# A change to a kernel

A Trainium2 kernel in raw Bass. Each change is traced through the code before it is run; then its result is given, and at the end why.

## The inputs

From the reference program:

~~~python
D_MODEL = 1024
BATCH = 1
SEQ = 256
DEPTH = 1
HEAD_DIM = 64
A_HEADS = 8
DIL_PATTERNS = ((128, 1), (512, 4), (2048, 16))
DIL_BLOCK = 128
B_HEADS = 8
B_KV_HEADS = 2
B_GROUP = B_HEADS // B_KV_HEADS
CMP_LEN = 32
CMP_STRIDE = 16
CMP_HIDDEN = 128
SEL_BLOCK = 64
SEL_TOPN = 16
SEL_Q_CHUNK = 64
CMP_OVERLAP = (1.0, 2.0, 2.0, 2.0, 1.0)
WIN_LEN = 512
WIN_BLOCK = 128
N_BRANCH = 3
REL_BUCKETS = 32
REL_MAX_DIST = 2048
N_HEADS_TOTAL = A_HEADS + B_HEADS
FFN_HIDDEN = ((-(-8 * D_MODEL // 3)) + 255) // 256 * 256
RMS_EPS = 1e-6
A_WIDTH = A_HEADS * HEAD_DIM
B_WIDTH = B_HEADS * HEAD_DIM
KV_WIDTH = B_KV_HEADS * HEAD_DIM
GATE_WIDTH = B_HEADS * N_BRANCH
IN_SPLITS = (A_WIDTH, A_WIDTH, A_WIDTH, B_WIDTH, KV_WIDTH, KV_WIDTH, KV_WIDTH, KV_WIDTH, KV_WIDTH, KV_WIDTH, GATE_WIDTH)
IN_WIDTH = sum(IN_SPLITS)
SCALE = HEAD_DIM ** -0.5
DEPTH_2 = 2
GRID_W = 64
CTX_LEN = 256
ATT_HEADS = 8
ATT_HEAD_DIM = 64
ATT_QK_DIM = ATT_HEADS * 2 * ATT_HEAD_DIM
Q_BLOCK = 128
def setup_inputs(seed=0):
    out = dict(first_inputs(seed))
    for name, value in second_inputs(seed + 1).items():
        if name != "x":
            out[name + "_2"] = value
    return out
def setup_inputs(seed=0):
    import zlib
    import numpy as np
    out = dict(_drawn_inputs(seed))
    spreads = {}
    factors = {'norm1_g': 6.628,
     'rel_bias': 3.438,
     'cmp_k_b1': 8.0,
     'cmp_v_b1': 8.0,
     'norm2_g': 3.781,
     'norm_f_g': 2.703,
     'norm_mix_g_2': 3.022,
     'conv_b_2': 8.0,
     'ssd_d_2': 8.0,
     'ssd_norm_g_2': 5.019,
     'lambda_q1_2': 3.237,
     'lambda_k1_2': 8.0,
     'lambda_q2_2': 6.235,
     'lambda_k2_2': 7.09,
     'attn_subln_g_2': 6.591}
    for name, (base, spread) in spreads.items():
        noise = np.random.default_rng([zlib.crc32(name.encode()), seed]).standard_normal(out[name].shape)
        drawn = base * np.exp(spread * noise) if base else spread * noise
        out[name] = jnp.asarray(drawn.astype(out[name].dtype))
    for name, factor in factors.items():
        out[name] = (out[name] * factor).astype(out[name].dtype)
    return out
~~~

## The kernel

This version passes the check below. Parts that the changes do not touch are left out, as marked.

~~~python
import math
from contextlib import ExitStack
import numpy as np
import concourse.bass as bass
from concourse import mybir
S = 256
T = 512
D = 1024
P = 128
KC = D // P
HD = 64
NEG = -1.0e30
EPS = 1e-6
FFN1 = 2816
FC1 = FFN1 // P
FFC = 4 * D // P
NG = 8
DI = 2048
QKV = 1024
SSD_Z = 3 * QKV
SSD_X = SSD_Z + DI
SSD_B = SSD_X + DI
SSD_C = SSD_B + 1024
SSD_DT = SSD_C + 1024
GATE_A = SSD_DT + 64
GATE_S = GATE_A + D
SLOTS = 10
LINE = 383
C_ID, C_UP, C_LO, C_ONE, C_PERM = 0, 128, 256, 384, 512
C_COS, C_SIN, C_CMP, C_SEL = 640, 896, 1152, 1182
C_END = 1184
PARAM_ROWS = {
    "norm1_g": (0, 0), "norm2_g": (0, 8), "norm_f_g": (0, 16), "mix0": (0, 24), "mix1": (0, 32),
    "mlp0": (0, 40), "mlp1": (0, 48), "final": (0, 56), "ssdg0": (0, 64), "ssdg1": (0, 80),
    "c": (0, 96), "cctx": (0, 104), "subln0": (0, 112), "subln1": (0, 113), "kb1": (0, 114), "vb1": (0, 115),
    "ada0": (1, 0), "ada1": (1, 48),
    "cwA0": (2, 0), "cwB0": (3, 0), "cb0": (3, 64), "cwA1": (4, 0), "cwB1": (5, 0), "cb1": (5, 64),
}
PARAM_SIZE = [116, 96, 96, 96, 96, 96]
PHASES = ["mix", "wout1", "norm2", "ffn1", "down1", "normf1"]
for _l in range(2):
    PHASES += [f"{n}{_l}" for n in ("ada", "mixnorm", "ssd", "att", "merge", "wout2", "mlpnorm", "f1", "f2")]
PHASES += ["normend", "out"]
NORMS = ["norm2", "normf1", "mixnorm0", "mlpnorm0", "mixnorm1", "mlpnorm1", "normend"]
ADA = {"ffn1": (0, 0, 8), "down1": (0, 8, 4), "f10": (1, 0, 8), "f20": (1, 8, 4)}
FWD = [2, 3, 0, 1]
BWD = [3, 2, 1, 0]
FRONT = ("x0", "x1", "B", "C", "z0", "z1")
YORDER = ([2, 3, 0, 1], [0, 1])
JOBS = ["A0", "B0", "A1", "B1", "A2", "B2", "A3", "B3"]
STEPS = [("A0", 1), ("A0", 0), ("C", 0), ("C", 1)]
for _j in JOBS[1:]:
    STEPS += ([(_j, 1), (_j, 0)] if _j[0] == "A" else
              [(_j, 1, "sel"), (_j, 1, "win"), (_j, 0, "sel"), (_j, 0, "win")])
FIRST = ("A0q", "A0k", "A0v", "par0", "pos")
FILL = {0: (("c0",), ("c1",)), 1: (("B01a", "B01b"), ("B23a", "B23b", "mlp", "Bka", "Bkb", "cmp")),
        2: (("Bva",), ("Bvb",)), 3: (("Bg",), ("A1q",)), 4: ((), ("A1k",)), 5: ((), ("A1v",)),
        6: (("h0",), ("h1",)), 7: (("h2",), ("h3",)), 8: ((), ("A2q",)), 9: ((), ("A2k",)), 10: ((), ("A2v",)),
        11: (("h4",), ("h5",)), 12: (("h6",), ("h7",)), 13: (("par1",), ("par2",)), 14: ((), ("A3q",)),
        15: ((), ("A3k",)), 16: ((), ("A3v",)), 17: ((), ("par3",)), 18: ((), ("par4",)), 19: ((), ("par5",))}
PIECES = list(FIRST) + [x for k in sorted(FILL) for part in FILL[k] for x in part]
LAST_OF = {"A0k": "A0q", "A1k": "A1q", "A2k": "A2q", "A3k": "A3q", "B01b": "B01a", "B23b": "B23a", "Bkb": "Bka", "Bvb": "Bva"}
def state_parts(l):
    parts = []
    for i, ch in enumerate(YORDER[l]):
        for d, order in enumerate((FWD, BWD)):
            if order.index(ch):
                parts.append((i, d, order.index(ch)))
    return parts
def t5_buckets(dist):
    large = 16 + (np.log(np.maximum(dist, 1).astype(np.float32) / np.float32(16))
                  / math.log(2048 / 16) * 16).astype(np.int32)
    return np.where(dist < 16, dist, np.minimum(large, 31))
def constants():
    c = np.zeros((P, C_END), np.float32)
    p = np.arange(P)
    c[:, C_ID:C_ID + P] = np.eye(P)
    c[:, C_UP:C_UP + P] = p[:, None] <= p[None]
# ... lines 79 to 99 left out
    lines = np.concatenate([np.tile(dilated, (8, 1)), np.tile(causal, (8, 1))]).astype(np.float32)
    return {"const": c, "onehot": hot, "lines": lines}
def span(at, n):
    return slice(at, at + n)
def chunked(w):
    return w.rearrange("(c p) n -> p c n", p=P)
def weight_tiles(a):
# ... lines 107 to 110 left out
    def col(key, w, at, n=P, k0=0, k1=KC):
        tiles.append((key, [((0, k1 - k0, 0, n), w[:, k0:k1, at:at + n])]))
    def two(key, w, at0, at1):
        tiles.append((key, [((0, KC, 0, 64), w[:, :, at0:at0 + 64]), ((0, KC, 64, 64), w[:, :, at1:at1 + 64])]))
    def ada(l, u):
        w = chunked(a["ada_w_2"][l])
        for j in range(4):
            tiles.append((("ada", l, u, j), [(None, w[:, 2 * j:2 * j + 2, 512 * u:512 * u + 512])]))
    for x in PIECES:
        if x[0] == "A":
            col(x, w1, int(x[1]) * P + 512 * "qkv".index(x[2]))
        elif x in ("c0", "c1"):
            two(x, w1, 2048 + 64 * int(x[1]), 2176 + 64 * int(x[1]))
        elif x in ("B01a", "B01b", "B23a", "B23b"):
            r = {"B01a": 0, "B01b": 1, "B23a": 2, "B23b": 3}[x]
            two(x, w1, 1536 + 64 * r, 1792 + 64 * r)
        elif x in ("Bka", "Bkb", "Bva", "Bvb"):
            col(x, w1, {"Bka": 2304, "Bkb": 2560, "Bva": 2432, "Bvb": 2688}[x])
        elif x == "Bg":
            col(x, w1, 2816, 24)
    half = [a["w_out"][0][512 + 256 * g:768 + 256 * g, :].rearrange("(c p) n -> p c n", p=64) for g in range(2)]
# ... lines 132 to 181 left out
def units_diff(layer):
    return [(h, qt, 0 if qt < 2 else S, T if qt < 2 else S) for h in range(8) for qt in range(2 if layer else 4)]
def build(nc, a, out):
    fp32 = mybir.dt.float32
    ALU = mybir.AluOpType
    ACT = mybir.ActivationFunctionType
    AX = mybir.AxisListType
# ... lines 189 to 196 left out
    cs_dram = nc.dram_tensor("cs_rows", [64, T], fp32, kind="Internal")
    line_dram = nc.dram_tensor("bias_lines", [16, LINE], fp32, kind="Internal")
    ctx = ExitStack()
    with ctx:
        def sb(name, shape):
            return ctx.enter_context(nc.sbuf_tensor(name, shape, fp32))
        def sem(name):
            return ctx.enter_context(nc.semaphore(name))
        hT = sb("hT", [P, KC, T])
        xnT = sb("xnT", [P, KC, T])
        W = sb("W", [P, SLOTS, KC, P])
        BIG = sb("BIG", [P, 16384])
        TMP = sb("TMP", [P, 13000])
# ... lines 210 to 218 left out
        PSA = ctx.enter_context(nc.psum_tensor("ps", [P, 8, 512], fp32))
        PS = [PSA[:, b, :] for b in range(8)]
# ... lines 221 to 223 left out
        ones = cst[:, C_ONE:C_ONE + P]
        def carve(region, *shapes):
            at, views = 0, []
            for shape in shapes:
                n = int(np.prod(shape))
                v = region[:, at:at + n]
                if len(shape) > 1:
                    names = "abcd"[:len(shape)]
                    v = v.rearrange(f"p ({' '.join(names)}) -> p {' '.join(names)}",
                                    **{x: k for x, k in zip(names[1:], shape[1:])})
                views.append(v)
                at += n
            assert at <= region.shape[1], (at, region.shape)
            return views
        mix1, biasraw, xin, w1c, rows, posrow, lamv, lamt = carve(
            BIG, (KC, S), (16, S), (4, D), (32, P), (6, P), (P,), (4, P), (4, HD))
        hid1, = carve(BIG, (FC1, S))
        (xw, qkA, vA, qB, kB, vB, SC, PT, blk, hidk, hidv, kcmp, vcmp, w2c, posT, gate1, cols, c8, Pc, PTc, onehot) = carve(
            TMP, (2, D), (2, 2, S), (2, 2, P), (4, S), (2, S), (2, 2, P), (3, 2, S), (2, T), (32, 2, 15), (2, 15),
            (2, 4, 32), (15,), (2, HD), (2, HD), (32,), (2, 24), (3, 6), (2, 4, 8), (2, 8, 32), (2, 2, P), (LINE,))
        ffs, = carve(TMP, (2, S))
        lines_c = TMP[0:16, 12100:12100 + LINE]
        lines_b = TMP[0:16, 12500:12500 + LINE]
        yz, attT, mT = carve(BIG, (16, T), (KC, T), (KC, T))
        csb, ec, zs = carve(BIG[:, 8192:], (4, 2, 4, P), (4, 4, P), (2, 2, T))
        hid2, = carve(BIG, (FFC, T))
        (tabs, ssq, xs, xc, xcd, cbm, btm, mt, H, ysq) = carve(
            TMP, (4, 4, 64), (T,), (4, T), (2, 4, S), (2, 2, S), (2, 4, P), (T,), (4, 4, P), (2, 3, S), (2, T))
        dtw = carve(BIG[:, 4096:], (T,), (T,), (T,), (T,), (T,), (T,), (4, HD), (T,))
        (qk, qkt, va, Pa, PTa, cola, otm, oss, junk) = carve(
            TMP[:, 1536:], (2, 2, T), (2, S), (2, 4, P), (2, 2, T), (2, T), (4, 8), (4, 8, P), (4, 8), (P,))
        mg, = carve(TMP[:, 1536:], (2, 2, T))
        fr, = carve(TMP[:, 1536:], (4, T))
        arow, = carve(TMP[:, 11000:], (2, T))
        ogt, = carve(TMP[:, 1536:], (2, D))
        slot_full = [sem(f"slot_full{s}") for s in range(SLOTS)]
        slot_used = [sem(f"slot_used{s}") for s in range(SLOTS)]
# ... lines 261 to 269 left out
        s_s0 = sem("mix_scores_first")
        s_sc, s_mx, s_ex, s_pn, s_tp, s_pt, s_pv, s_job = (
            sem(f"mix_{x}") for x in ("scores", "max", "exp", "prob", "probT", "probTs", "value", "kept"))
        line_ps, line_sb, line_out, bias_in = sem("line_ps"), sem("line_sb"), sem("line_out"), sem("bias_in")
        n_sq, n_sum, n_ms, n_rt, n_x = (sem(f"norm_{x}") for x in ("squares", "sum", "mean", "root", "scaled"))
        u_sc, u_mx, u_ex, u_pn, u_tp, u_pt, u_pv, u_out = (
            {k: sem(f"{k}_{x}") for k in ("att",)}
            for x in ("scores", "max", "exp", "prob", "probT", "probTs", "value", "kept_out"))
        kept = {k: sem(f"{k}_kept") for k in ("att",)}
        ada_kept, ada_cols, ada_added = sem("ada_rows_kept"), sem("ada_columns"), sem("ada_added")
# ... lines 280 to 300 left out
        ends = [x for x in PIECES if x not in LAST_OF.values()]
        by_act = [x for x in ends if x not in ("c0", "c1")]
        def on_bank(x):
            return ends.index(x) % 2
        def kept_of(x):
            return (p_added, int(x[1]) + 1) if x in ("c0", "c1") else (p_kept, by_act.index(x) + 1)
        def values_until(s):
            return sum(1 for u in STEPS[:s + 1] if u[0] != "C")
        def job_of(s):
            return JOBS.index(STEPS[s][0])
        def last_of_job(s):
            return STEPS[s][0] != "C" and (s + 1 == len(STEPS) or STEPS[s + 1][0] != STEPS[s][0])
        def begin(eng, ph):
            if phase_no[ph]:
                eng.wait_ge(phase_done, 3 * phase_no[ph])
        def end(eng):
            eng.drain()
            eng.sem_inc(phase_done, 1)
        def made(eng, key):
            n = number[key]
            eng.wait_ge(slot_used[n % SLOTS], n // SLOTS + 1)
        def flat(v):
            return v.rearrange("p a b -> p (a b)")
        def wide_slot(s):
            return flat(W[:, s, :, :]).rearrange("p (k n) -> p k n", n=512)
        def wide(l):
            return S if l else T
        def segments(n):
            return [(0, 0, S)] + ([(1, S, T)] if n == T else [])
        def tap(l, g, t, k):
            return prmT[:, 2 + 2 * l + k // 3, span(32 * (k % 3) + (2 * g, 2 * g + 1, g + 16, g + 24)[t], 1)]
        block = ctx.enter_context(nc.Block())
        @block.sync
        def _(sp):
            for t in range(2):
                sp.dma_start(xin[:, t, :], a["x"][0, t * P:(t + 1) * P, :]).then_inc(in_x[t], 16)
            for n, (key, parts) in enumerate(tiles):
# ... lines 338 to 340 left out
                for where, ap in parts:
                    if where is None:
                        dst = wide_slot(s)
                    else:
                        c0, k, col0, m = where[0:4]
                        rows_of = slice(0, P) if len(where) == 4 else span(where[4], 64)
                        dst = W[rows_of, s, c0:c0 + k, col0:col0 + m]
                    sp.dma_start(dst, ap).then_inc(slot_full[s], 16)
            for t in range(2):
# ... lines 350 to 353 left out
        def _(pool):
# ... lines 355 to 357 left out
            def row(name, src):
                g, r = PARAM_ROWS[name]
                n = src.shape[0]
                pool.dma_start(rows[r:r + n, g, :], src).then_inc(in_rows, 16)
            def vec(v):
                return v.rearrange("(r p) -> r p", p=P)
# ... lines 364 to 371 left out
            for l in range(2):
                row(f"mix{l}", vec(a["norm_mix_g_2"][l]))
                row(f"mlp{l}", vec(a["norm_mlp_g_2"][l]))
                row(f"ssdg{l}", vec(a["ssd_norm_g_2"][l]))
                row(f"subln{l}", vec(a["attn_subln_g_2"][l]))
# ... lines 377 to 392 left out
            for l in range(2):
                for d, x in enumerate("fb"):
                    pool.dma_start(small[32 * d:32 * d + 32, l:l + 1],
                                   a[f"dt_bias_{x}_2"][l].rearrange("(h o) -> h o", o=1)).then_inc(in_small, 16)
                    pool.dma_start(small[32 * d:32 * d + 32, 2 + l:3 + l],
                                   a[f"a_log_{x}_2"][l].rearrange("(h o) -> h o", o=1)).then_inc(in_small, 16)
            pool.dma_start(flat(dall), a["ssd_d_2"].rearrange("(o l) h -> o (l h)", o=1).to_broadcast([P, 64]))\
                .then_inc(in_small, 16)
            for k, x in enumerate(("q1", "k1", "q2", "k2")):
                pool.dma_start(lamv[:, k, :], a[f"lambda_{x}_2"].rearrange("(o l) d -> o (l d)", o=1)
                               .to_broadcast([P, P])).then_inc(in_small, 16)
            for l in range(2):
# ... lines 405 to 410 left out
                R = lambda x, n: pool.wait_ge(ssd[l, x], n)
                def broadcast(g, i):
                    ch = order[i]
                    if g:
                        R("mexp", 2 * (n_ch * (g - 1) + i) + 2)
                        R("eexp", len(parts) * (g - 1) + max(k for k, part in enumerate(parts) if part[0] == i) + 1)
                    for d in range(2):
                        pool.dma_start(csb[:, ch, d, :, :], bass.AP(
                            tensor=cs_dram, offset=(g * 4 + 32 * d) * T + ch * P, ap=[[0, P], [T, 4], [1, P]]))\
                            .then_inc(csb_in[ch], 16)
# ... lines 421 to 443 left out
        def _(act):
            A = nc.scalar.activation
            def copy(dst, src):
                return A(dst, src, ACT.Copy)
            def squares(name, n):
                k = NORMS.index(name)
                begin(act, name)
                for c in range(KC):
                    A(xnT[:, c, 0:n], hT[:, c, 0:n], ACT.Square).then_inc(n_sq, 1)
                act.wait_ge(n_ms, k + 1)
                A(rb[:, 0:n], rb[:, 0:n], ACT.Sqrt).then_inc(n_rt, 1)
            def shifted(name, l, which, n):
                squares(name, n)
                k = NORMS.index(name)
                for c in range(KC):
                    act.wait_ge(n_x, 8 * k + c + 1)
                    for m, lo, hi in segments(n):
                        A(xnT[:, c, lo:hi], xnT[:, c, lo:hi], ACT.Identity, bias=modc[:, l, 24 * which + c, m:m + 1])
                end(act)
# ... lines 463 to 470 left out
            act.wait_ge(g1_t, 1)
            copy(prmT[:, 0, 0:8], PS[6][:, 0:8]).then_inc(g1_e, 1)
            for t in range(2):
                act.wait_ge(x_ms[t], 1)
                A(small[:, 50 + t:51 + t], small[:, 50 + t:51 + t], ACT.Sqrt).then_inc(x_rt[t], 1)
            act.wait_ge(x_t[1], 1)
            for c in range(4, 8):
                A(xnT[:, c, 0:S], PS[c // 2][:, (c % 2) * S:(c % 2) * S + S], ACT.Copy,
                  scale=prmT[:, 0, c:c + 1]).then_inc(x_e[1], 1)
            def keep(x):
                act.wait_ge(p_done, ends.index(x) + 1)
                b = PS[on_bank(x)]
                if x[0] == "A" and x[2] == "k":
                    i = int(x[1])
                    if i >= 2:
                        act.wait_ge(s_sc, max(s for s, u in enumerate(STEPS) if u[0] == f"A{i - 2}") + 1)
                    last = copy(flat(qkA[:, i % 2, :, :]), b)
                elif x[0] == "A":
                    i = int(x[1])
                    if i >= 2:
                        act.wait_ge(s_pv, values_until(max(s for s, u in enumerate(STEPS) if u[0] == f"A{i - 2}")))
                    last = copy(flat(vA[:, i % 2, :, :]), b[:, 0:S])
                elif x in ("B01b", "B23b"):
                    last = copy(flat(qB[:, span(2 * (x == "B23b"), 2), :]), b)
                elif x == "Bkb":
                    last = copy(flat(kB), b)
                elif x == "Bvb":
                    last = copy(vB.rearrange("p b t c -> p (b t c)"), b)
                elif x == "Bg":
                    last = A(flat(gate1), b[:, 0:48], ACT.Sigmoid)
                elif x == "mlp":
                    kb, vb = (prmT[:, 0, span(PARAM_ROWS[n][1], 1)] for n in ("kb1", "vb1"))
                    A(flat(hidk), b[:, 0:30], ACT.Gelu_apprx_tanh, bias=kb)
                    act.wait_ge(set_z, 1)
                    last = A(hidv[:, :, :, 0:15], PS[5][:, 0:30].rearrange("p (g n) -> p g n", g=2).unsqueeze(2)
                             .to_broadcast([P, 2, 4, 15]), ACT.Gelu_apprx_tanh, bias=vb)
                elif x == "cmp":
                    copy(kcmp[:, :], b[:, 0:15])
                    last = copy(flat(vcmp), b[:, 32:32 + P])
                elif x[0] == "h":
                    last = copy(hT[:, int(x[1]), :], b)
                elif x == "par0":
                    last = copy(prmT[:, 0, 8:PARAM_SIZE[0]], b[:, 8:PARAM_SIZE[0]])
                elif x == "pos":
                    last = copy(posT[:, :], b[:, 0:32])
                else:
                    g = int(x[3])
                    last = copy(prmT[:, g, 0:PARAM_SIZE[g]], b[:, 0:PARAM_SIZE[g]])
                last.then_inc(p_kept, 1)
            def fill(s, part):
                for x in FILL.get(s, ((), ()))[part]:
                    if x in by_act:
                        keep(x)
            def turned(s):
                u = STEPS[s]
                act.wait_ge(s_tp, s + 1)
                if u[0] == "C":
                    last = copy(PTc[:, :, u[1], :], PS[5][:, 0:S].rearrange("p (g q) -> p g q", g=2))
                else:
                    if s >= 2:
                        act.wait_ge(s_pv, values_until(s - 2))
                    n = 2 * P * (u[1] + 1)
                    last = copy(PT[:, s % 2, 0:n], PS[5][:, 0:n])
                last.then_inc(s_pt, 1)
            for x in FIRST:
                if x in by_act:
                    keep(x)
            for s in range(len(STEPS) + 2):
                if s < len(STEPS):
                    u = STEPS[s]
                    act.wait_ge(s_mx, s + 1)
                    c = cols[:, s % 3, :]
# ... lines 543 to 577 left out
            for l in range(2):
# ... lines 579 to 587 left out
                R = lambda x, n: act.wait_ge(ssd[l, x], n)
                def wide_of(t):
                    return T if t < 3 else n_tok
                def center(g, t):
                    made(act, ("ssd", l, g, FRONT[t]))
                    if g:
                        R("tr", 3 * g)
                        if t < 2:
                            R("skip", 2 * (g - 1) + t + 1)
                        if t == 3:
                            R("ec", len(parts) * g)
                    n = wide_of(t)
                    A(xs[:, t, 0:n], PS[t % 2][:, 0:n], ACT.Copy, scale=tap(l, g, t, 2)).then_inc(ssd[l, "center"], 1)
                def activated(g, t):
                    R("conv", 4 * g + t + 1)
                    n = wide_of(t)
                    A(xs[:, t, 0:n], xs[:, t, 0:n], ACT.Silu, bias=tap(l, g, t, 5)).then_inc(ssd[l, "xs"], 1)
                def gated(g, t):
                    made(act, ("ssd", l, g, f"z{t}"))
                    if g >= 2:
                        R("y1", 2 * (g - 2) + 2)
                    A(zs[:, g % 2, t, 0:n_tok], PS[t][:, 0:n_tok], ACT.Silu).then_inc(ssd[l, "gated"], 1)
# ... lines 610 to 630 left out
                def finish(g):
                    for t in range(2):
                        R("y1", 2 * g + t + 1)
                        if g:
                            R("acc", 2 * g - 1)
                        y = yz[:, 2 * g + t, 0:n_tok]
                        A(ysq[:, t, 0:n_tok], y, ACT.Square).then_inc(ssd[l, "ysq"], 1)
                        A(y, y, ACT.Copy, scale=prmT[:, 0, span(64 + 16 * l + 2 * g + t, 1)])
# ... lines 639 to 642 left out
                act.wait_ge(dt_pe, 6 * l + 2)
                copy(flat(tabs[:, 0, :, :]), PS[5][:, 0:256]).then_inc(dt_act, 1)
                act.wait_ge(dt_pe, 6 * l + 3)
                copy(flat(tot), PS[6][:, 0:256]).then_inc(dt_act, 1)
                center(0, 2)
                act.wait_ge(dt_pe, 6 * l + 6)
                A(flat(tabs[:, 3, :, :]), PS[3][:, 0:256], ACT.Exp).then_inc(dt_act, 1)
                act.wait_ge(dt_dve, 9 * l + 8)
                act.drain()
# ... lines 652 to 657 left out
                for g in range(NG):
                    more = g < NG - 1
                    R("tr", 3 * g + 1)
                    if g:
                        R("states", 3 * g)
                    copy(btm[:, :], PS[6][:, :]).then_inc(ssd[l, "btm"], 1)
                    decays(g, 0)
                    decays(g, 1)
# ... lines 666 to 690 left out
                def keep(h, t):
                    made(act, ("att", l, h, t))
                    if t == "q":
                        A(qk[:, h % 2, 0, 0:n_tok], PS[4][:, 0:n_tok], ACT.Copy, scale=HD ** -0.5).then_inc(kept["att"], 1)
                    elif t == "k":
                        copy(qk[:, h % 2, 1, :], PS[5][:, :]).then_inc(kept["att"], 1)
                    else:
                        if h >= 2:
                            act.wait_ge(u_pv["att"], 32 * l + (h - 1) * nq)
                        copy(flat(va[:, h % 2, :, :]), PS[4][:, :]).then_inc(kept["att"], 1)
                def prob_t(s):
                    nk = us[s][3]
                    act.wait_ge(u_tp["att"], 32 * l + s + 1)
                    if s >= 2:
                        act.wait_ge(u_pv["att"], 32 * l + s - 1)
                    copy(PTa[:, s % 2, 0:nk], PS[6][:, 0:nk]).then_inc(u_pt["att"], 1)
                def squares_of(s):
                    h, qt = us[s][0:2]
                    act.wait_ge(u_out["att"], 32 * l + s + 1)
                    if s:
                        act.wait_ge(o_sq, 32 * l + s)
                    A(junk[:, :], otm[:, qt, h, :], ACT.Square, accum_out=oss[:, qt, h:h + 1]).then_inc(o_sq, 1)
# ... lines 713 to 764 left out
            for t in range(2):
                for half in range(2):
                    act.wait_ge(out_t, 2 * t + half + 1)
                    k = copy(ogt[:, t, 512 * half:512 * half + 512], PS[2 * t + half][:, :])
                k.then_inc(out_e, 1)
            end(act)
        @block.tensor
        def _(pe):
            mm = nc.tensor.matmul
            def tile(key):
                n = number[key]
                pe.wait_ge(slot_full[n % SLOTS], full_at[n])
                return W[:, n % SLOTS, :, :]
            def give(last, key):
                last.then_inc(slot_used[number[key] % SLOTS], 1)
            def product(keys, dst, rhs, m=P, chunks=KC):
                k, total = 0, chunks
                for key in keys:
                    w = tile(key)
                    for c in range(min(KC, total - k)):
                        last = mm(dst, w[:, c, 0:m], rhs(k), start=k == 0, stop=k == total - 1)
                        k += 1
                    give(last, key)
                return last
            def token_major(key, dst, tiles, width):
                w = tile(key)
                for t in range(tiles):
                    for c in range(KC):
                        last = mm(dst(t), xnT[:, c, t * P:(t + 1) * P], w[:, c, 0:width],
                                  start=c == 0, stop=c == KC - 1)
                give(last, key)
                return last
            def ada_rows(l, u):
                n = 12 * l + u
                if n >= 2:
                    pe.wait_ge(ada_kept, n - 1)
                for j in range(4):
                    tile(("ada", l, u, j))
                    w = wide_slot(number["ada", l, u, j] % SLOTS)
                    for k in range(2):
                        c = 2 * j + k
                        g = 32 * (c % 4)
                        last = mm(PS[n % 2][g:g + 32, :], cact[:, c, :], w[:, k, :], start=c < 4, stop=c >= 4)
                    give(last, ("ada", l, u, j))
            def ada_columns(l, u):
                n = 12 * l + u
                pe.wait_ge(ada_kept, n + 1)
                if n >= 2:
                    pe.wait_ge(ada_added, n - 1)
                for t in range(4):
                    last = mm(PS[2][:, 8 * (n % 2) + 2 * t:8 * (n % 2) + 2 * t + 2], arow[:, n % 2, t * P:(t + 1) * P],
                              cst[:, C_SEL:C_SEL + 2], start=True, stop=True)
                last.then_inc(ada_cols, 1)
            def ada(ph, i):
                if ph in ADA:
                    l, first, n = ADA[ph]
                    if 0 < i <= n:
                        ada_columns(l, first + i - 1)
                    if i < n:
                        ada_rows(l, first + i)
            def norm(name, n):
                k = NORMS.index(name)
                begin(pe, name)
                for c in range(KC):
                    pe.wait_ge(n_sq, 8 * k + c + 1)
                    last = mm(PS[0][:, 0:n], ones, xnT[:, c, 0:n], start=c == 0, stop=c == KC - 1)
                last.then_inc(n_sum, 1)
                end(pe)
# ... lines 833 to 846 left out
            x1 = lambda k: xnT[:, k, 0:S]
            def evicted(x):
                pe.wait_ge(*kept_of(x))
            def free_bank(x):
                n = ends.index(x)
                if n >= 2:
                    evicted(ends[n - 2])
            def piece(x):
                end_of = {v: k for k, v in LAST_OF.items()}.get(x, x)
                if end_of != x or x not in LAST_OF:
                    free_bank(end_of)
                b = PS[on_bank(end_of)]
                at = S if x in LAST_OF else 0
                if x in tiles_named and x not in ("Bg", "Bva", "Bvb") and not (x[0] == "A" and x[2] == "v"):
                    last = product([x], b[:, at:at + S], x1)
                elif x in tiles_named:
                    w = 24 if x == "Bg" else P
                    last = token_major(x, lambda t: b[:, at + t * w:at + t * w + w], 2, w)
                elif x == "mlp":
                    evicted("c0")
                    evicted("c1")
                    pe.wait_ge(in_w, 64)
                    for j in range(32):
                        for n in range(2):
                            last = mm((b if n == 0 else PS[5])[:, 0:30], w1c[64 * n:64 * n + 64, j, :],
                                      blk[64 * n:64 * n + 64, j, :, :].rearrange("p g n -> p (g n)"),
                                      start=j == 0, stop=j == 31)
                elif x == "cmp":
                    evicted("mlp")
                    for g in range(2):
                        mm(b[64 * g:64 * g + 64, 0:15], w2c[:, 0, :], hidk[:, g, :], start=True, stop=True)
                    for g in range(2):
                        last = mm(b[:, 32 + 64 * g:96 + 64 * g], hidv[:, g, :, :].rearrange("p r n -> p (r n)"), w2c[:, 1, :],
                                  start=True, stop=True)
                elif x[0] == "h":
                    pe.wait_ge(in_ctx, 16)
                    for t in range(4):
                        last = nc.tensor.transpose(b[:, t * P:(t + 1) * P], xin[:, t, int(x[1]) * P:int(x[1]) * P + P], ident)
                elif x == "pos":
                    last = nc.tensor.transpose(b[:, 0:32], posrow[0:32, :], ident[0:32, 0:32])
                else:
# ... lines 888 to 894 left out
            def fill(s, part):
                for x in FILL.get(s, ((), ()))[part]:
                    piece(x)
            def scores(s, h):
                u = STEPS[s]
                b = PS[2 + s % 3]
                if h:
# ... lines 902 to 904 left out
                if u[0] == "C":
                    evicted("B23b")
                    evicted("cmp")
                    for r in range(4):
                        last = mm(b[:, (4 * h + r) * 32:(4 * h + r) * 32 + 15],
                                  qB[64 * h:64 * h + 64, r, u[1] * P:(u[1] + 1) * P], kcmp[64 * h:64 * h + 64, :],
                                  start=True, stop=True)
                else:
                    i = int(u[0][1])
                    if u[0][0] == "A":
                        evicted(u[0] + "k")
                        q, k = qkA[:, i % 2, 0, :], qkA[:, i % 2, 1, :]
                    else:
                        evicted("Bkb")
                        q, k = qB[:, i, :], kB[:, int(u[2] == "win"), :]
                    nk = P * (u[1] + 1)
                    last = mm(b[:, h * nk:(h + 1) * nk], q[64 * h:64 * h + 64, u[1] * P:(u[1] + 1) * P],
                              k[64 * h:64 * h + 64, 0:nk], start=True, stop=True)
                last.then_inc(s_sc if h else s_s0, 1)
            def turn(s):
                u = STEPS[s]
                pe.wait_ge(s_pn, s + 1)
                if s:
                    pe.wait_ge(s_pt, s)
                if u[0] == "C":
                    for g in range(2):
                        last = nc.tensor.transpose(PS[5][:, g * P:(g + 1) * P], Pc[:, u[1], 4 * g:4 * g + 4, :]
                                                   .rearrange("p r n -> p (r n)"), ident)
                else:
                    for h in range(2):
                        for kb in range(u[1] + 1):
                            n = h * (u[1] + 1) + kb
                            last = nc.tensor.transpose(PS[5][:, n * P:(n + 1) * P], SC[:, s % 3, h, kb * P:(kb + 1) * P], ident)
                last.then_inc(s_tp, 1)
            def values(s):
                u = STEPS[s]
                if u[0] == "C":
                    return
                i, qt = int(u[0][1]), u[1]
                pe.wait_ge(s_pt, s + 1)
                job = job_of(s)
                out = PS[6 + job % 2]
                if job >= 2:
                    pe.wait_ge(s_job, job - 1)
                terms = []
                if u[0][0] == "B" and u[2] == "sel":
                    evicted("Bvb")
                    terms.append([(vcmp[32 * i:32 * i + 32, h, :], PTc[32 * i:32 * i + 32, h, qt, :]) for h in range(2)])
                for kb in range(qt + 1):
                    if u[0][0] == "A":
                        evicted(u[0] + "v")
                        v = vA[:, i % 2, kb, :]
                    else:
                        v = vB[:, int(u[2] == "win"), kb, :]
                    terms.append([(v[:, 64 * h:64 * h + 64], PT[:, s % 2, (h * (qt + 1) + kb) * P:(h * (qt + 1) + kb + 1) * P])
                                  for h in range(2)])
                opens = len(u) == 2 or u[2] == "sel"
                closes = len(u) == 2 or u[2] == "win"
                for n, term in enumerate(terms):
                    for h, (lhs, rhs) in enumerate(term):
                        last = mm(out[64 * h:64 * h + 64, qt * P:(qt + 1) * P], lhs, rhs,
                                  start=opens and n == 0, stop=closes and n == len(terms) - 1)
                last.then_inc(s_pv, 1)
            for x in FIRST:
                piece(x)
            for s in range(len(STEPS) + 3):
                if s < len(STEPS):
                    scores(s, 0)
                fill(s, 0)
                if s >= 3:
                    values(s - 3)
                if s < len(STEPS):
                    scores(s, 1)
                if 2 <= s < len(STEPS) + 2:
                    turn(s - 2)
                fill(s, 1)
            end(pe)
            def dense(ph, times, keys_of, dst, rhs, chunks=KC):
                begin(pe, ph)
                b = g_before[ph]
                n = len(keys_of(0))
                for i in range(times):
                    for t, keys in enumerate(keys_of(i)):
                        pe.wait_ge(g_free, i * n + (b + t + 5 - n))
                        product(keys, dst(t), rhs, chunks=chunks)
                    ada(ph, i)
                if ph in ADA and ADA[ph][2] == times:
                    ada(ph, times)
                end(pe)
            def single(ph):
                return lambda i: [[(ph, i, t)] for t in range(4)]
# ... lines 996 to 1001 left out
            for l in range(2):
# ... lines 1003 to 1013 left out
                R = lambda x, n: pe.wait_ge(ssd[l, x], n)
                def front(g, t):
                    if t >= 2:
                        R("conv", 4 * g + t - 1)
                    elif g:
                        R("gated", 2 * (g - 1) + t + 1)
                    n = T if t < 3 else nt
                    product([("ssd", l, g, FRONT[t])], PS[t % 2][:, 0:n], lambda k: xnT[:, k, 0:n])
# ... lines 1022 to 1053 left out
                def outputs(g, i):
# ... lines 1055 to 1057 left out
                    R("ec", len(parts) * g + here[-1][0] + 1)
                    R("h", 3 * g + max(n for _, _, n in here))
                    if i == 0:
                        R("xc", g + 1)
# ... lines 1062 to 1100 left out
                last.then_inc(dt_pe, 1)
                mm(PS[3][:, 0:256], ones, flat(tot), start=True, stop=True).then_inc(dt_pe, 1)
                for t in range(3, 6):
                    front(0, t)
# ... lines 1105 to 1169 left out
                def scores(s):
                    h, qt, k0, nk = us[s]
                    if qt == 0:
                        pe.wait_ge(roped, 8 * l + h + 1)
                    if s >= 2:
                        pe.wait_ge(u_ex["att"], 64 * l + 2 * (s - 1))
                    for c in range(2):
                        last = mm(PS[2 * (s % 2) + c][:, 0:nk], qk[64 * c:64 * c + 64, h % 2, 0, qt * P:(qt + 1) * P],
                                  qk[64 * c:64 * c + 64, h % 2, 1, k0:k0 + nk], start=True, stop=True)
                    last.then_inc(u_sc["att"], 1)
                def turn(s):
                    nk = us[s][3]
                    pe.wait_ge(u_pn["att"], 32 * l + s + 1)
                    if s:
                        pe.wait_ge(u_pt["att"], 32 * l + s)
                    for kb in range(nk // P):
                        last = nc.tensor.transpose(PS[6][:, kb * P:(kb + 1) * P], Pa[:, s % 2, 0, kb * P:(kb + 1) * P], ident)
                    last.then_inc(u_tp["att"], 1)
                def values(s):
                    h, qt, k0, nk = us[s]
                    pe.wait_ge(u_pt["att"], 32 * l + s + 1)
                    if qt == 0:
                        pe.wait_ge(kept["att"], 24 * l + 3 * h + 3)
                    if s:
                        pe.wait_ge(u_out["att"], 32 * l + s)
                    for kb in range(nk // P):
                        last = mm(PS[7][:, qt * P:(qt + 1) * P], PTa[:, s % 2, kb * P:(kb + 1) * P],
                                  va[:, h % 2, k0 // P + kb, :], start=kb == 0, stop=kb == nk // P - 1)
                    last.then_inc(u_pv["att"], 1)
                for _ in pieces(0):
# ... lines 1200 to 1219 left out
                def gates(i):
                    for n, t in enumerate(("ga", "gs")):
                        if i >= 2:
                            pe.wait_ge(m_sig, 16 * l + 2 * (i - 2) + n + 1)
                        else:
                            pe.wait_ge(kept["att"], 24 * l + 24)
                            pe.wait_ge(rot_read, 8 * l + 8)
                            if i == 1:
                                pe.wait_ge(u_pt["att"], 32 * l + len(us))
                                pe.wait_ge(u_out["att"], 32 * l + len(us))
                        product([("merge", l, i, t)], PS[4 + 2 * (i % 2) + n][:, 0:nt], xn)
                def normed(qt):
                    pe.wait_ge(o_nm, 4 * l + qt + 1)
                    for half in range(2):
                        if qt >= 2:
                            pe.wait_ge(o_kept, 8 * l + 2 * (qt - 2) + half + 1)
                        for h in range(4):
                            last = nc.tensor.transpose(PS[2 * (qt % 2) + half][:, h * P:(h + 1) * P],
                                                       otm[:, qt, 4 * half + h, :], ident)
                        last.then_inc(o_tr, 1)
                def merged(i):
                    if i >= 2:
                        pe.wait_ge(m_done, 8 * l + i - 1)
                    else:
                        pe.wait_ge(o_kept, 8 * l + 2 * nq)
                    product([("merge", l, i, "ao")], PS[2 * (i % 2)][:, 0:nt], lambda k: attT[:, k, 0:nt])
                    product([("merge", l, i, "so0"), ("merge", l, i, "so1")], PS[2 * (i % 2) + 1][:, 0:nt],
                            lambda k: yz[:, k, 0:nt], chunks=16)
# ... lines 1248 to 1273 left out
        def _(dve):
            V = nc.vector
            def prm(name, n=1, k=0):
                g, r = PARAM_ROWS[name]
                return prmT[:, g, r + k:r + k + n]
# ... lines 1279 to 1309 left out
            V.memset(Pc.rearrange("p q h n -> p (q h n)"), 0.0).then_inc(set_z, 1)
            V.memset(flat(cact), 0.0).then_inc(set_z, 1)
            dve.sem_inc(g_free, 4)
            dve.wait_ge(in_line, 48)
# ... lines 1314 to 1329 left out
            def windows(x):
                g = int(x[1])
                dve.wait_ge(*kept_of("pos"))
                dve.wait_ge(p_done, ends.index(x) + 1)
                raw = PS[on_bank(x)][:, 0:S].rearrange("p (n l) -> p l n", l=16)
                for half in range(2):
                    last = V.tensor_tensor(blk[:, 16 * half:16 * half + 16, g, :], raw[:, :, half:half + 15],
                                           posT[:, 16 * half:16 * half + 16].unsqueeze(2).to_broadcast([P, 16, 15]), ALU.add)
                last.then_inc(p_added, 1)
            def gate_of(u, h):
                return gate1[:, u[1], span(12 * h + 3 * int(u[0][1]) + (1 if u[2] == "sel" else 2), 1)]
            def maximum(s):
                u = STEPS[s]
# ... lines 1343 to 1360 left out
                else:
# ... lines 1362 to 1365 left out
                    dve.drain()
                    V.tensor_reduce(c[:, 0:2], SC[:, s % 3, :, 0:nk], AX.X, ALU.max, negate=True).then_inc(s_mx, 1)
            def weighted(s):
                u = STEPS[s]
                c = cols[:, s % 3, :]
                dve.wait_ge(s_ex, s + 1)
                if u[0] == "C":
                    p = Pc[:, u[1], :, 0:15]
                    c = c8[:, u[1], :, :]
                    dve.wait_ge(*kept_of("Bg"))
                    V.tensor_reduce(c[:, 1, :], p, AX.X, ALU.add)
                    dve.drain()
# ... lines 1378 to 1395 left out
            def job_out(s):
                u = STEPS[s]
                dve.wait_ge(s_pv, values_until(s))
                n = int(u[0][1]) + 4 * (u[0][0] == "B")
                V.tensor_copy(mix1[:, n, :], PS[6 + job_of(s) % 2][:, 0:S]).then_inc(s_job, 1)
# ... lines 1401 to 1430 left out
            def last_key(ph, i, n, t):
                return (ph, i, {"down1": 3 * t + 2, "f20": 4 * t + 3, "f21": 4 * t + 3}.get(ph, t))
# ... lines 1433 to 1464 left out
            for l in range(2):
# ... lines 1466 to 1508 left out
                R = lambda x, n: dve.wait_ge(ssd[l, x], n)
# ... lines 1510 to 1522 left out
                def per_head(table, ch, d, g):
                    return tabs[:, table, ch, span(g * 4 + 32 * d, 4)].unsqueeze(2).to_broadcast([P, 4, HD])
                def decayed(g, step):
                    for d, chunks in enumerate((FWD, BWD)):
                        ch = chunks[step]
                        last = V.tensor_tensor(xcd[:, d, step % 2, :].rearrange("p (h e) -> p h e", e=HD),
                                               PS[4 + ch // 2][:, (ch % 2) * S:(ch % 2) * S + S]
                                               .rearrange("p (h e) -> p h e", e=HD), per_head(1, ch, d, g), ALU.mult)
                    last.then_inc(ssd[l, "xcd"], 1)
                def carried(g, step):
                    R("states", 3 * g + step + 1)
                    ps = PS[6 + step % 2][:, :].rearrange("p (d c) -> p d c", d=2)
                    if step == 0:
                        V.tensor_copy(H[:, :, 0, :], ps).then_inc(ssd[l, "h"], 1)
                        return
                    for d, chunks in enumerate((FWD, BWD)):
                        V.tensor_tensor(H[:, d, step, :].rearrange("p (h e) -> p h e", e=HD),
                                        H[:, d, step - 1, :].rearrange("p (h e) -> p h e", e=HD),
                                        per_head(3, chunks[step], d, g), ALU.mult)
                    dve.drain()
                    V.tensor_tensor(H[:, :, step, :], H[:, :, step, :], ps, ALU.add).then_inc(ssd[l, "h"], 1)
                def masked(g, i):
                    for d in range(2):
                        c = 2 * (n_ch * g + i) + d
                        R("mexp", c + 1)
                        V.tensor_tensor(mt[:, c % 4, :, :], mt[:, c % 4, :, :],
                                        cbm[:, d, order[i], :].unsqueeze(1).to_broadcast([P, 4, P]), ALU.mult)\
                            .then_inc(ssd[l, "mready"], 1)
# ... lines 1551 to 1628 left out
                def rope(h):
                    cs = lambda c: cst[:, c:c + S].unsqueeze(1).to_broadcast([P, 2, S])
                    dve.wait_ge(rot, 8 * l + h + 1)
                    V.tensor_tensor(qkt[:, :, :], PS[5][:, :].rearrange("p (n t) -> p n t", n=2), cs(C_SIN), ALU.mult)\
                        .then_inc(rot_read, 1)
                    V.tensor_tensor(qk[:, h % 2, :, 0:S], qk[:, h % 2, :, 0:S], cs(C_COS), ALU.mult)
                    dve.drain()
                    V.tensor_tensor(qk[:, h % 2, :, 0:S], qk[:, h % 2, :, 0:S], qkt[:, :, :], ALU.add).then_inc(roped, 1)
                def out_of(s):
                    h, qt = us[s][0:2]
                    dve.wait_ge(u_pv["att"], 32 * l + s + 1)
                    V.tensor_scalar(otm[:, qt, h, :], PS[7][:, qt * P:(qt + 1) * P], cola[:, s % 4, 4:5], None, ALU.mult)\
                        .then_inc(u_out["att"], 1)
# ... lines 1642 to 1706 left out
NAMES = [
# ... lines 1708 to 1713 left out
def kernel(**inputs):
    import concourse.bacc as bacc
    from concourse.bass_utils import run_bass_kernel_spmd
    nc = bacc.Bacc("TRN2", target_bir_lowering=False, num_devices=1)
    arrays, aps = {}, {}
    for name, value in [(n, np.ascontiguousarray(inputs[n])) for n in NAMES] + list(constants().items()):
        arrays[f"in_{name}"] = value
        aps[name] = nc.dram_tensor(f"in_{name}", value.shape, mybir.dt.from_np(value.dtype), kind="ExternalInput").ap()
    out = nc.dram_tensor("out_0", (1, S, D), mybir.dt.float32, kind="ExternalOutput").ap()
    build(nc, aps, out)
    r = run_bass_kernel_spmd(nc, [arrays], core_ids=[0])
    return r.results[0]["out_0"]
~~~

## The check

Each version is built for the chip and then run in the instruction-level simulator with its race detector on. The run must end, and the outputs must be finite and agree with the reference within bounds. A version can fail by a data race, a semaphore race, a deadlock, NaN or inf, wrong values, a read of memory that it has not written, or a refusal by the build. The simulator fills memory that was never written with NaN and refuses most reads of bytes that still belong to an earlier tile.

## Change 1, to the kernel above

~~~diff
--- before.py
+++ after.py
@@ -47,17 +47,16 @@
 BWD = [3, 2, 1, 0]
 FRONT = ("x0", "x1", "B", "C", "z0", "z1")
 YORDER = ([2, 3, 0, 1], [0, 1])
-JOBS = ["A0", "B0", "A1", "B1", "A2", "B2", "A3", "B3"]
-STEPS = [("A0", 1), ("A0", 0), ("C", 0), ("C", 1)]
-for _j in JOBS[1:]:
-    STEPS += ([(_j, 1), (_j, 0)] if _j[0] == "A" else
-              [(_j, 1, "sel"), (_j, 1, "win"), (_j, 0, "sel"), (_j, 0, "win")])
+JOBS = ["A0", "A1", "A2", "A3", "B0", "B1", "B2", "B3"]
+STEPS = [(_j, _q) for _j in JOBS[0:4] for _q in (1, 0)] + [("C", 0), ("C", 1)]
+for _j in JOBS[4:]:
+    STEPS += [(_j, 1, "sel"), (_j, 1, "win"), (_j, 0, "sel"), (_j, 0, "win")]
 FIRST = ("A0q", "A0k", "A0v", "par0", "pos")
-FILL = {0: (("c0",), ("c1",)), 1: (("B01a", "B01b"), ("B23a", "B23b", "mlp", "Bka", "Bkb", "cmp")),
-        2: (("Bva",), ("Bvb",)), 3: (("Bg",), ("A1q",)), 4: ((), ("A1k",)), 5: ((), ("A1v",)),
-        6: (("h0",), ("h1",)), 7: (("h2",), ("h3",)), 8: ((), ("A2q",)), 9: ((), ("A2k",)), 10: ((), ("A2v",)),
-        11: (("h4",), ("h5",)), 12: (("h6",), ("h7",)), 13: (("par1",), ("par2",)), 14: ((), ("A3q",)),
-        15: ((), ("A3k",)), 16: ((), ("A3v",)), 17: ((), ("par3",)), 18: ((), ("par4",)), 19: ((), ("par5",))}
+FILL = {0: (("A1q", "A1k"), ("A1v",)), 1: (("h0",), ("h1",)), 2: (("A2q", "A2k"), ("A2v",)), 3: (("c0",), ("c1",)),
+        4: (("A3q", "A3k"), ("A3v",)), 5: (("B01a", "B01b"), ("B23a", "B23b")), 6: ((), ("mlp",)),
+        7: (("Bka", "Bkb"), ("cmp",)), 8: (("Bva",), ("Bvb",)), 9: (("Bg",), ("h2", "h3")), 10: ((), ("h4",)),
+        11: ((), ("h5",)), 12: ((), ("h6",)), 13: ((), ("h7",)), 14: ((), ("par1",)), 15: ((), ("par2",)),
+        16: ((), ("par3",)), 17: ((), ("par4",)), 18: ((), ("par5",))}
 PIECES = list(FIRST) + [x for k in sorted(FILL) for part in FILL[k] for x in part]
 LAST_OF = {"A0k": "A0q", "A1k": "A1q", "A2k": "A2q", "A3k": "A3q", "B01b": "B01a", "B23b": "B23a", "Bkb": "Bka", "Bvb": "Bva"}
 def state_parts(l):
~~~

### Trace

1. The diff, hunk by hunk.
   - `JOBS` becomes A0..A3, then B0..B3. This changes `job_of`, hence banks `PS[6 + job % 2]` and the counts on `s_job`.
   - `STEPS` becomes: 0-1 A0, 2-3 A1, 4-5 A2, 6-7 A3, 8-9 C, 10-13 B0, 14-17 B1, 18-21 B2, 22-25 B3. This alters `s % 3` (SC, cols, banks 2 to 4), `s % 2` (PT), and the counts on `s_sc`, `s_pv`, `s_pt`, `s_tp`.
   - `FILL` is redistributed over steps 0 to 18. `PIECES`, `ends`, `by_act`, `on_bank` (banks 0/1) and the weight tile order follow from it.

2. Lengths. The old `STEPS` has 4 + 3*2 + 4*4 = 26 entries, and the new one has 8 + 2 + 16 = 26. The old list has 24 non-C steps, as does the new one. Totals of `s_sc` and `s_pv` at the end of the phase are unchanged.

3. Are all pieces still present once? A1, A2, A3 q/k/v, c0, c1, B01a/b, B23a/b, mlp, Bka, Bkb, cmp, Bva, Bvb, Bg, h0 to h7, par1 to par5: each appears once. `weight_tiles` loops over `PIECES`, as does the PE through `FILL`, so ring order and use order agree as far as printed.

4. `job_of` on a C step would index "C" in `JOBS` and fail, but printed callers avoid that: `values` returns first for C, and `job_out` only makes sense for a job. `last_of_job(7)` compares A3 with C, giving True. That closes.

5. The new `ends`, with first halves of pairs removed: 0 A0k, 1 A0v, 2 par0, 3 pos, 4 A1k, 5 A1v, 6 h0, 7 h1, 8 A2k, 9 A2v, 10 c0, 11 c1, 12 A3k, 13 A3v, 14 B01b, 15 B23b, 16 mlp, 17 Bkb, 18 cmp, 19 Bvb, 20 Bg. `free_bank(x)` waits for the eviction of the entry two earlier.

6. First trips on PE. Iteration 0: `scores(0, 0)` after A0k is kept, then A1q and A1k into bank 0, needing par0 evicted; `scores(0, 1)`; then A1v, needing pos evicted. Iteration 1: h0 needs A1k evicted, h1 needs A1v evicted. The ACT keeps for A1 have `i = 1`, so neither `i >= 2` wait applies. These trips close.

7. Iteration 2 on PE: `scores(2, 0)` needs A1k kept, which holds. A2q and A2k need h0 evicted, A2v needs h1 evicted. `turn(0)` is issued before A2v.

8. The ACT side of A2k. `keep("A2k")` waits `s_sc` for the last A0 step plus one: `max(...)` is 1, so the value is 2. `scores(1, 1)` gives that in PE iteration 1, before A2k's own product. It closes.

9. The ACT side of A2v. Here `act.wait_ge(s_pv, values_until(max(s for s, u in enumerate(STEPS) if u[0] == f"A{i - 2}")))` gives `values_until(1)`, which is 2. So ACT stays at this keep until `s_pv` reaches 2. Who supplies it? Only `values` has `last.then_inc(s_pv, 1)`. PE calls `values(s - 3)`: iteration 3 runs `values(0)` for `s_pv` 1, and iteration 4 runs `values(1)` for `s_pv` 2. The keep of A2v therefore cannot finish until PE reaches iteration 4.

10. Can PE reach iteration 4? Iteration 3 in order: `scores(3, 0)`; `fill(3, 0)` = c0; `values(0)`; `scores(3, 1)`; `turn(1)`; `fill(3, 1)` = c1. For c0, `free_bank` needs `ends[8]` = A2k evicted, which step 8 allows. For c1, `free_bank` takes n = 11 and calls `evicted(ends[9])`, the eviction of A2v. `kept_of("A2v")` is `(p_kept, by_act.index + 1)`; c0 and c1 are not in `by_act` and stand after A2v, so its index is 9 and the wait is `p_kept >= 10`.

11. Can `p_kept` reach 10 without the A2v keep? Each `keep` adds 1 by `last.then_inc(p_kept, 1)`, on ACT alone, in `by_act` order. Nine keeps precede A2v (A0k, A0v, par0, pos, A1k, A1v, h0, h1, A2k). The tenth is A2v itself. The c pieces count on `p_added`, so they do not help.

12. The cycle: ACT at A2v waits for `s_pv` 2; that comes from `values(1)` in PE iteration 4; PE cannot leave iteration 3 because c1 waits for `p_kept` 10; that comes from ACT's A2v keep. The Trainium skill's architecture overview says each engine has its own instruction stream and program counter and meets the others only through semaphores, so neither stream can go past its own wait. The c1 wait precedes `values(1)` in the PE stream, and nothing lets the latter overtake.

13. Do the hidden ACT lines 543 to 577 matter? They place `fill` and `turned` in the loop. If `turned(0)` comes after the A2v keep, PE stops even earlier, at `values(0)` waiting for `s_pt` 1. If it comes before, PE stops at `turn(1)` or at c1. An ACT loop placing the A2v keep later still needs it in the end, and PE still cannot pass c1 before it. Every placement leaves the cycle. The hidden waits in `scores` can only add waits.

14. The old order for comparison of the count: A2v stood at step 10, where `values(1)` had already run at iteration 4, so the same wait was satisfied. The move to step 2 puts the product six iterations before the middle of the phase and ahead of A0's values.

15. A3v, briefly: it stands in `fill(4, 1)` and its keep needs `values_until(3)` = 4, from PE iteration 6. B23b at `fill(5, 1)` needs `ends[13]` = A3v evicted. This is a second cycle of the same form, lying behind the first.

16. mlp at `fill(6, 1)`, briefly: it writes `PS[5][:, 0:30]` right after `turn(4)` has written PS[5]. Its waits are `free_bank` (B01b), c0, c1 and `in_w`; none is `s_pt` 5, so `turned(4)` on ACT reading PS[5] is unordered with it. In the old code mlp stood at step 1, before any `turn`. The PSUM page of the skill states that a TensorE write and a ScalarE read of one bank × quadrant at once collide. This is a real second fault, but execution stops three iterations before it.

17. Weighing. Is any race reachable before iteration 3? A1 fills the other half of `qkA` and `vA`; h0 and h1 go to hT after `in_ctx`; banks 0 and 1 are gated by `free_bank`. None is seen in printed lines; `maximum` and `weighted` are partly left out. The cycle between A2v's keep and c1's bank wait is met first and is certain on every schedule. The forecast is that the kernel will hang.

Verdict before the run: it deadlocks (chance of passing: 2 in 100).

### Result

The version deadlocked.

~~~text
DeadlockException: Deadlock detected!
simulate(): machine quiescent with 17 timeline(s) still parked — deadlock:
  Core 0: ACT waits for PE, PE waits for ACT.
  Core 0: ACT is stuck at I-1739 (Activation, kernel.py:446): mix_value (Sem157) is 1 and must be >= 2. PE I-4868 (Matmult, kernel.py:964) would add 1, but comes 32 instructions after I-4830, where PE is stuck; 22 more instructions would add to it.
  Core 0: PE is stuck at I-4830 (EventSemaphore, just before kernel.py:784): piece_kept (Sem148) is 9 and must be >= 10. ACT I-1739 (Activation, kernel.py:446) would add 1, but ACT is stuck at it; 20 more instructions would add to it.
  Core 0: SP is stuck at I-91 (DMACopy, kernel.py:
~~~

## Trying a fix

Steps 9 to 12 found this cycle: ACT at `mix_value` 1 of 2 is A2v's keep, PE at `piece_kept` 9 of 10 is c1. A2v and A3v must follow `values(1)` and `values(3)`. Step 16's `mlp` must precede `turn(0)`, with `cmp` confirming its eviction; that needs c0 and c1 early.

~~~diff
--- before.py
+++ after.py
@@ -53,7 +53,7 @@
     STEPS += [(_j, 1, "sel"), (_j, 1, "win"), (_j, 0, "sel"), (_j, 0, "win")]
 FIRST = ("A0q", "A0k", "A0v", "par0", "pos")
-FILL = {0: (("A1q", "A1k"), ("A1v",)), 1: (("h0",), ("h1",)), 2: (("A2q", "A2k"), ("A2v",)), 3: (("c0",), ("c1",)),
-        4: (("A3q", "A3k"), ("A3v",)), 5: (("B01a", "B01b"), ("B23a", "B23b")), 6: ((), ("mlp",)),
-        7: (("Bka", "Bkb"), ("cmp",)), 8: (("Bva",), ("Bvb",)), 9: (("Bg",), ("h2", "h3")), 10: ((), ("h4",)),
+FILL = {0: (("c0",), ("c1",)), 1: (("A1q", "A1k"), ("A1v", "mlp", "cmp")), 2: (("A2q", "A2k"), ("h0",)), 3: (("h1",), ()),
+        4: (("A3q", "A3k"), ("A2v",)), 5: (("B01a", "B01b"), ("B23a", "B23b")), 6: ((), ("A3v",)),
+        7: (("Bka", "Bkb"), ()), 8: (("Bva",), ("Bvb",)), 9: (("Bg",), ("h2", "h3")), 10: ((), ("h4",)),
         11: ((), ("h5",)), 12: ((), ("h6",)), 13: ((), ("h7",)), 14: ((), ("par1",)), 15: ((), ("par2",)),
         16: ((), ("par3",)), 17: ((), ("par4",)), 18: ((), ("par5",))}
~~~

A2v now follows `values(1)` in iteration 4 and A3v follows `values(3)` in iteration 6, ahead of `values(4)` and `values(6)` in iterations 7 and 9. `cmp` waits for `mlp` before `turn(0)` writes `PS[5]`. Every piece still occurs once, and the job order stays. The remaining risk is a left-out ACT, DVE or Pool line that assumes the old job order, such as the arrival of the bias. That risk is moderate. Chance of passing: 77 in 100.

The patched version passed the check.

The pass confirms the new `FILL`: both slot waits are met and the crossing is gone. The patched version was not run on a chip. "must precede" is too strong: `mlp` could stay in `fill(6, 1)` if PE waited for `turned(4)` before it and for the eviction of `mlp` before `turn(5)`. "must follow" is not proved by the printed code. A late c1 alone is not shown to serve, because `values(1)` also needs `turned(1)` from ACT, and the left-out ACT loop decides whether that copy comes before A2v's keep. The patch cures the hang and keeps the job order, but gives up the late c0, c1, `mlp` and `cmp`, and it moves the A1 pieces, A2v and A3v later. No move was tested alone.

## Why change 1 failed

The rule that decides the case comes from the code: in two in-order streams with crossed waits, a piece's keep may wait for a count only if the other engine reaches the source of that count without needing that keep or anything that stands after it in the keep's own stream. The Trainium skill's architecture overview gives the separate streams.

In the passing kernel A2v stood at step 10, after `values(1)` in iteration 4, which protected these lines. A chip would hang likewise (not run).

The trace in hindsight. The forecast of the trace was right, and steps 9 to 12 decided it.

One figure is false. Step 14 says the move puts the product "six iterations before the middle of the phase". A2v moved from step 10 to step 2, eight steps, and the middle of 26 steps is 13, eleven later.

Step 13 left three stopping places open, `values(0)`, `turn(1)` and c1, because the ACT loop is left out. `s_pv` at 1 shows that `values(0)` ran, so `turned(0)` was done. The wait for `piece_kept` 10 then places PE at c1, after `turn(1)`. Step 3 rested partly on the incomplete `weight_tiles`.

Step 15's second cycle goes in the patched version because A3v stands in `fill(6, 1)`, after `values(3)`. Step 16's unordered PS[5] write was not reached by the failing run. Step 16 missed its other side: no printed wait keeps `turn(5)` from overwriting PS[5] before ACT has read the result of `mlp`, since `cmp`, which waits for that eviction, comes after `turn(5)`. The patched version puts `mlp` and `cmp` before `turn(0)`, so it does not have it, and no run showed that fault by itself.

To carry over. When pieces sharing two banks and a two-slot buffer are moved earlier in a software pipeline, find for each slot-reuse wait the iteration that supplies its count. Then check that the other engine, before it reaches the instruction that supplies the count, needs neither the eviction of that same piece nor anything that the evicting engine issues after it.
